# A change to a kernel

A Trainium2 kernel in raw Bass. Each change is traced through the code before it is run; then its result is given, and at the end why.

## The inputs

From the reference program:

~~~python
D_MODEL = 2048
BATCH = 1
SEQ = 256
DEPTH = 1
POOL_WIDTH = D_MODEL // 2
POOL_WINDOWS = (2, 4, 8, 16)
POOL_GROUP = POOL_WIDTH // len(POOL_WINDOWS)
LRU_WIDTH = D_MODEL // 2
LRU_HEADS = 8
LRU_HEAD_DIM = LRU_WIDTH // LRU_HEADS
CONV_WIDTH = 4
LRU_C = 8.0
MIX_WIDTH = POOL_WIDTH + LRU_WIDTH
IN_PROJ_WIDTH = POOL_WIDTH + 2 * LRU_WIDTH
PEER_HEADS = 8
PEER_N_KEYS = 128
PEER_N_EXPERTS = PEER_N_KEYS * PEER_N_KEYS
PEER_D_KEY = 256
PEER_HALF = PEER_D_KEY // 2
PEER_TOPK = 16
PEER_CHUNK = 128
EPS = 1e-6
CHUNK = 64
Q_BLOCK = 128
SB_HEADS = 8
SB_HEAD_DIM = 128
D_SB = SB_HEADS * SB_HEAD_DIM
D_CONV = D_MODEL // 2
CONV_WIDTH_2 = 31
D_FF = 4 * D_MODEL
IN_SPLITS = (D_SB, D_SB, D_SB, D_CONV, D_CONV, D_MODEL, D_MODEL)
D_IN = sum(IN_SPLITS)
_drawn_inputs = setup_inputs
def setup_inputs(seed=0):
    out = dict(first_inputs(seed))
    for name, value in second_inputs(seed + 1).items():
        if name != "x":
            out[name + "_2"] = value
    return out
def setup_inputs(seed=0):
    import zlib
    import numpy as np
    out = dict(_drawn_inputs(seed))
    spreads = {}
    factors = {'pool_b': 3.428,
     'gate_a_b': 22.026,
     'gate_x_b': 21.4,
     'g_pre_mix_2': 3.081,
     'g_conv_ln_2': 46.533,
     'b_conv_ln_2': 44.447,
     'g_post_mix_2': 10.321,
     'g_pre_mlp_2': 32.573,
     'g_post_mlp_2': 62.31,
     'b_in_2': 4.02,
     'b_dw_2': 5.443}
    for name, (base, spread) in spreads.items():
        noise = np.random.default_rng([zlib.crc32(name.encode()), seed]).standard_normal(out[name].shape)
        drawn = base * np.exp(spread * noise) if base else spread * noise
        out[name] = __import__('jax').numpy.asarray(drawn.astype(out[name].dtype))
    for name, factor in factors.items():
        out[name] = (out[name] * factor).astype(out[name].dtype)
    return out
~~~

## The kernel

This version passes the check below. Parts that the changes do not touch are left out, as marked.

~~~python
from contextlib import ExitStack
import concourse.bass as bass
from concourse import mybir
from concourse.alu_op_type import AluOpType as ALU
F32 = mybir.dt.float32
F32R = mybir.dt.float32r
U32 = mybir.dt.uint32
ACT = mybir.ActivationFunctionType
AX = mybir.AxisListType
T = 256
NRAW = 3
NW = 5
HALF = 8 * 128
TAPS = 31
COLS = [("g1", 16), ("pool_b", 8), ("pool_scale", 8), ("conv_w", 32), ("conv_b", 8), ("gab", 8), ("gxb", 8),
        ("lam", 8), ("g2", 16), ("gf", 16), ("gpm", 16), ("b_in", 72), ("w_dw", 8 * TAPS), ("b_dw", 8),
        ("gcl", 8), ("bcl", 8), ("gpost", 16), ("gpmlp", 16), ("gpostmlp", 16), ("eps", 1), ("eps16", 1)]
COL0 = {}
NCOL = 0
for _n, _c in COLS:
    COL0[_n] = NCOL
    NCOL += _c
CI, CTRI, CONE, CIOTA, CRC, CEND = 0, 128, 256, 384, 512, 576
N = 544
LX, PL, GT, OT, WQ = 0, 8, 16, 24, 40
UB = [56, 72] + [120 + 32 * c for c in range(6)]
VB = [88, 104] + [136 + 32 * c for c in range(6)]
F0, SG, MG, YO = 312, 352, 384, 400
M0 = 416
UPB = [M0 + 32 * c for c in range(4)]
DNB = [M0 + 16 + 32 * c for c in range(4)]
PAIRS = (VB[0], M0)
OUT_ORDER = (6, 7, 4, 5, 2, 3, 0, 1)
POOL_G = (3, 2, 1, 0)
# ... lines 35 to 62 left out
STAGE = [stage_of(u) for u in range(N)]
HALVES = []
# ... lines 65 to 69 left out
NH = len(HALVES)
POS = [[0, 0] for _ in range(N)]
for _h, (_u, _p) in enumerate(HALVES):
    POS[_u][_p] = _h
BANK = [u + max(0, min(u, YO) - MG) for u in range(N + 1)]
SCALED = []
# ... lines 76 to 79 left out
TSQ = []
_n = 0
for _u in range(N):
    TSQ.append(_n)
    _n += {"gt": 1, "ot": 1, "wq": 1, "u": 1, "gb": 1, "ga": 1, "qkv": 1, "sg": 1, "mg": 2, "up": 1}.get(STAGE[_u][0], 0)
    if _u == F0 - 1:
        NORM_TS = _n
        _n += 1
MIX = ((0, 1), (1, 2), (2, 4), (4, 6), (6, 8), (8, 10), (10, 12), (12, 14), (14, 16))
MIX_POOL = (2, 4, 6, 8)
MIX_OF = [n for n, (a, b) in enumerate(MIX) for _ in range(a, b)]
def evacuated_at(u):
    held = {0: 2, WQ: WQ + 2, F0: F0 + 3, F0 + 1: F0 + 3}
    return [w for w in range(max(0, u - 3), min(u, N)) if held.get(w, w + 1) == u]
def split_ahead(u):
    return [h for h in (2 * u + 3, 2 * u + 4) if h < NH]
MIX_D = {0: 2, 1: 4, 3: 6, 5: 8, 7: 10}
FD_OF = {0: 2, 2: 4, 3: 6, 5: 8, 6: 9, 7: 11}
FP_OF = {1: 2, 4: 4, 6: 5}
TAIL_END = [7, 13, 18, 22]
SPREAD_AT = [q for q in range(66) if q not in (16, 25)]
TOP_AT, CAND_AT = {}, {}
for _u in range(WQ + 4, WQ + 22):
    if _u >= WQ + 6 and _u % 2 == 0:
        CAND_AT[(_u - WQ - 6) // 2] = len(TOP_AT) + len(CAND_AT)
# ... lines 105 to 108 left out
DW_READY = {u: sum(w in range(F0 + 1, SG, 5) for v in range(F0, u + 1) for w in evacuated_at(v)) for u in range(F0, MG)}
def build(nc, ins, out):
    ctx = ExitStack()
    with ctx:
        def sb(name, shape, dt=F32):
            return ctx.enter_context(nc.sbuf_tensor(name, shape, dt))
        def ps(name):
            return ctx.enter_context(nc.psum_tensor(name, [128, 512], F32))
        def sem(name):
            return ctx.enter_context(nc.semaphore(name))
        def region(nbytes, name, *layouts):
            out = {}
            for layout in layouts:
                with ExitStack() as c:
                    for n, shape, dt in layout:
                        out[n] = c.enter_context(nc.sbuf_tensor(n, shape, dt))
            sb(name, [128, nbytes // 4])
            return out
        raw = [sb(f"raw{i}", [128, HALF]) for i in range(NRAW)]
        hi = [sb(f"hi{i}", [128, 8, 128], F32R) for i in range(NW)]
        lo = [sb(f"lo{i}", [128, 8, 128], F32R) for i in range(NW)]
        ZA = sb("ZA", [128, 16, 512], F32R)
        X = sb("X", [128, 16, T])
# ... lines 132 to 169 left out
        R1, R2, R3 = (sb(f"R{i}", [128, T]) for i in range(3))
# ... lines 171 to 174 left out
        GB = [ps(f"G{i}") for i in range(4)]
        MB = [ps(f"M{i}") for i in range(4)]
        scr = nc.dram_tensor("g_scratch", [8, 128, T * 16], F32, kind="Internal").ap()
        ident, tri, ones, iota = (con[:, c:c + 128] for c in (CI, CTRI, CONE, CIOTA))
        iota16 = con[:, CIOTA:CIOTA + 16]
        ZB, Y, S1, O, CV, A1, Gc = zb["ZB"], ry["Y"], zb["S1"], ry["O"], ry["CV"], rr["A1"], rr["Gc"]
# ... lines 181 to 188 left out
        UC = [rr[f"UC{i}"] for i in range(5)]
        SGS, SGC = rr["SGS"], rr["SGC"]
        def C(name, i=0):
            return col[:, COL0[name] + i:COL0[name] + i + 1]
        def over(r, n):
            return r[:, :].unsqueeze(1).broadcast_to([128, n, T])
# ... lines 195 to 201 left out
        s_hi, s_lo, s_mm, s_low, s_join, s_scl = (
            sem(n) for n in ("s_hi", "s_lo", "s_mm", "s_low", "s_join", "s_scl"))
# ... lines 204 to 207 left out
        s_mean, s_root, s_rcp, s_sqr, s_acc = (sem(n) for n in ("s_mean", "s_root", "s_rcp", "s_sqr", "s_acc"))
# ... lines 209 to 223 left out
        s_ucp, s_sgl, s_glu, s_dw, s_qkv, s_vtm, s_vt, s_qk, s_zt, s_spx, s_spm1, s_spk, s_trm, s_tri, s_msk, s_ex, s_avm, s_av = (
            sem(n) for n in ("s_ucp", "s_sgl", "s_glu", "s_dw", "s_qkv", "s_vtm", "s_vt", "s_qk", "s_zt", "s_spx", "s_spm1", "s_spk", "s_trm", "s_tri", "s_msk", "s_ex", "s_avm", "s_av"))
        s_sig, s_lns, s_lnu, s_lnc, s_lnq, s_lnt, s_lnx, s_sil = (
            sem(n) for n in ("s_sig", "s_lns", "s_lnu", "s_lnc", "s_lnq", "s_lnt", "s_lnx", "s_sil"))
        s_mg, s_u, s_yg, s_pmd, s_pmp, s_rsd, s_rsp, s_rsq, s_rss, s_rn = (
            sem(n) for n in ("s_mg", "s_u", "s_yg", "s_pmd", "s_pmp", "s_rsd", "s_rsp", "s_rsq", "s_rss", "s_rn"))
        s_rl, s_dy, s_yd, s_fd, s_fp = (
            sem(n) for n in ("s_rl", "s_dy", "s_yd", "s_fd", "s_fp"))
        def weights(u, p):
            st, i, c = STAGE[u]
            ks = range(8 * p, 8 * p + 8)
            if st == "lx":
                return ins["w_in"][8 + i, p], ZA, ks
            if st == "pl":
                return ins["w_in"][2 * POOL_G[i // 2] + i % 2, p], ZA, ks
            if st == "gt":
                return ins["w_in"][16 + i, p], ZA, ks
            if st == "ot":
                return ins["w_out"][i, p], ZB, ks if p else OUT_ORDER
            if st == "wq":
                return ins["wq"][i, p], ZA, ks
            if st == "u":
                return ins["pu"][16 * c + i, p], ZA, ks
            if st == "v":
                return ins["pv"][i, 2 * c + p], ZB, ks
            if st == "gb":
                return ins["w_in2"][32 + i, p], ZA, ks
            if st == "ga":
                return ins["w_in2"][24 + i, p], ZA, ks
            if st == "qkv":
                return ins["w_in2"][8 * c + i, p], ZA, ks
            if st == "sg":
                return ins["w_in2"][40 + 16 * c + i, p], ZA, ks
            if st == "mg":
                return ins["w_sc"][i, p], ZB, ks
            if st == "yo":
                return ins["w_o"][i, p], ZA, ks
            if st == "up":
                return ins["w_up"][16 * c + i, p], ZA, ks
            return ins["w_down"][i, 2 * c + p], ZB, ks
        def done(u, p=1):
            return POS[u][p] + 1
        xcut = (0, 1, 5, 10, 16)
        def spread_seq(k, v):
            return 2 * k + v + (k >= 8) + (k >= 12)
        def sync_program(sp_):
            for h, (u, p) in enumerate(HALVES):
                if h >= NRAW:
                    sp_.wait_ge(s_lo, h - NRAW + 1)
                sp_.dma_start(raw[h % NRAW][:, :], weights(u, p)[0]).then_inc(s_raw[h % NRAW], 16)
            for n in range(8):
                if n in (1, 4, 6):
                    sp_.wait_ge(s_fp, FP_OF[n])
                else:
                    sp_.wait_ge(s_fd, FD_OF[n])
                sp_.dma_start(out[:, 2 * n:2 * n + 2, :], X[:, 2 * n:2 * n + 2, :]).then_inc(s_out, 16)
            sp_.wait_ge(s_out, 128)
        def tensor_program(pe):
            def operand_ready(u, k):
                st, i, c = STAGE[u]
                if u == LX:
                    pe.wait_ge(s_zx, k + 1)
                elif u == OT and k < 8:
                    pe.wait_ge(s_zp, OUT_ORDER.index(k) + 1)
                elif u == OT:
                    pe.wait_ge(s_zg, k - 7)
# ... lines 290 to 307 left out
            def weights_ready(h):
                pe.wait_ge(s_lo, h + 1)
            def bank_free(b):
                if b >= 4:
                    pe.wait_ge(s_join, b - 3)
            def product(u, p, n, k, G, first, last):
                w = POS[u][p] % NW
                Z = weights(u, p)[1]
                pe.matmul(G[:, 0:512], hi[w][:, k % 8, :], Z[:, k, :], start=first, stop=False, skip_group_check=True)
                m = pe.matmul(G[:, 0:256], lo[w][:, k % 8, :], Z[:, k, 0:256], start=False, stop=last, skip_group_check=True)
                if n == 7:
                    m.then_inc(s_mm, 1)
            def half(u, p):
                apart = STAGE[u][0] == "mg"
                b = BANK[u] + (p if apart else 0)
                weights_ready(POS[u][p])
                if apart or p == 0:
                    bank_free(b)
                for n, k in enumerate(weights(u, p)[2]):
                    operand_ready(u, k)
                    product(u, p, n, k, GB[b % 4], n == 0 and (apart or p == 0), n == 7 and (apart or p == 1))
            def pair(u):
                for w in (u, u + 1):
                    bank_free(BANK[w])
                for p in range(2):
                    for w in (u, u + 1):
                        weights_ready(POS[w][p])
                    for n, k in enumerate(range(8 * p, 8 * p + 8)):
                        operand_ready(u, k)
                        for w in (u, u + 1):
                            product(w, p, n, k, GB[BANK[w] % 4], p == 0 and n == 0, p == 1 and n == 7)
            def total(m, a, b=None, sem_a=None, sem_b=None):
                pe.wait_ge(*sem_a)
                t = pe.matmul(MB[m][:, 0:256], ones, a[:, :], start=True, stop=b is None, skip_group_check=True)
                if b is not None:
                    pe.wait_ge(*sem_b)
                    t = pe.matmul(MB[m][:, 0:256], ones, b[:, :], start=False, stop=True, skip_group_check=True)
                return t
            def gates(j):
                M = MB[(j + 1) % 4]
                if j == 0:
                    pe.wait_ge(s_gaw, 16)
                    pe.wait_ge(s_gxw, 16)
                if j >= 4:
                    pe.wait_ge(s_sg, 2 * j - 6)
                pe.wait_ge(s_cv, 4 * j + 4)
                pe.matmul(M[:, 0:256], ry["gaw"][:, j, :], XC[:, j, :], start=True, stop=True, skip_group_check=True)
                pe.matmul(M[:, 256:512], ry["gxw"][:, j, :], XC[:, j, :], start=True, stop=True,
                          skip_group_check=True).then_inc(s_gate, 1)
            def pool_dense(n):
                g, M, d = POOL_G[n], MB[(n + 1) % 4], upab[(POOL_G[n] + 1) % 2]
                if n == 0:
                    pe.wait_ge(s_poolw, 16)
                    pe.wait_ge(s_sg, 16)
                pe.wait_ge(s_tail, TAIL_END[n])
                for mi in range(2):
                    for ki in range(2):
                        t = pe.matmul(M[:, 256 * mi:256 * mi + 256], ry["poolw"][:, g, ki, 128 * mi:128 * mi + 128],
                                      d[:, ki, 16:272], start=ki == 0, stop=ki == 1, skip_group_check=True)
                t.then_inc(s_pmm, 1)
            def scores(i):
                M, S = MB[(14 + i) % 4], tS[TSQ[WQ + i] % 4]
# ... lines 370 to 380 left out
            def spread(k):
# ... lines 382 to 385 left out
                for v in range(2):
                    q = spread_seq(k, v)
                    M = MB[q % 4]
# ... lines 389 to 398 left out
            def turn(m, src, ready, *free):
                if free:
                    pe.wait_ge(*free)
                pe.wait_ge(*ready)
                pe.transpose(MB[m][:, 0:128], src, ident).then_inc(s_tr, 1)
            def attention(a, step):
# ... lines 405 to 423 left out
                if step == 2:
                    pe.wait_ge(s_spk, a + 1)
                    pe.wait_ge(s_vt, a + 1)
                    for n in range(2):
                        M, S = MB[(3, 0)[n]], sp[a % 2]
# ... lines 429 to 432 left out
                if step == 3:
                    pe.wait_ge(s_ex, a + 1)
                    pe.wait_ge(s_zt, 2 * a + 1)
                    M, Z = MB[1], zs[a % 2]
# ... lines 437 to 443 left out
            for u in range(N + 1):
# ... lines 445 to 490 left out
                    if 0 <= u - (F0 + 10 * a + 11) < 4:
                        attention(a, u - (F0 + 10 * a + 11))
                if u == SG + 16:
                    total(2, R1, None, (s_lns, 1)).then_inc(s_mean, 1)
                if u == SG + 20:
                    total(3, acc[0], None, (s_lnt, 1)).then_inc(s_mean, 1)
                if u == M0 + 10:
                    total(2, acc[0], None, (s_rss, 1)).then_inc(s_mean, 1)
        def walk(u, evac, prep):
            units, halves = evacuated_at(u), split_ahead(u)
            if u == M0:
                halves = []
            if len(units) > 1:
                for h in halves[:1]:
                    prep(h)
                for n, w in enumerate(units[:-1]):
                    for part in (1, 2, 3):
                        evac(w, part)
                    if n == 0:
                        for h in halves[1:]:
                            prep(h)
                halves = []
            if units:
                evac(units[-1], 1)
            for h in halves[:1]:
                prep(h)
            if units:
                evac(units[-1], 2)
            for h in halves[1:]:
                prep(h)
            if units:
                evac(units[-1], 3)
        def scalar_program(act):
            def prep(h):
                r, w = h % NRAW, h % NW
                act.wait_ge(s_raw[r], 16 * (h // NRAW + 1))
                if h >= NW:
                    act.wait_ge(s_mm, h - NW + 1)
                act.activation(hi[w][:, :, :], raw[r][:, :].rearrange("p (k n) -> p k n", k=8), ACT.Copy).then_inc(s_hi, 1)
            def low(u, n=0):
                b = BANK[u] + n
                act.wait_ge(s_mm, done(u, 0 if STAGE[u][0] == "mg" and n == 0 else 1))
                if b >= 3:
                    act.wait_ge(s_join, b - 2)
                act.activation(tA[b % 3][:, :], GB[b % 4][:, 256:512], ACT.Copy).then_inc(s_low, 1)
            def evac(u, part):
                st, i, c = STAGE[u]
                b = tS[TSQ[u] % 4]
                if part == 1:
                    if u == M0 - 1:
                        prep(2 * M0 + 3)
                    low(u)
                if st == "gt" and part == 2:
                    act.wait_ge(s_scl, SCALED[u])
                    act.activation(b[:, :], b[:, :], ACT.Gelu_apprx_tanh).then_inc(s_gel, 1)
                if st == "gt" and part == 3:
                    if i == 0:
                        act.wait_ge(s_scan, 8)
                    act.wait_ge(s_gm, i + 1)
                    act.activation(ZB[:, 8 + i, 0:256], b[:, :], ACT.Copy).then_inc(s_zgh, 1)
                if st == "ot" and part == 1:
                    act.wait_ge(s_xa, i + 1)
                    if i >= 3:
                        act.wait_ge(s_acc, i - 2)
                    act.activation((tQ[(i - 1) % 2] if i else acc[0])[:, :], X[:, i, :], ACT.Square).then_inc(s_sqr, 1)
                if st == "ot" and part == 3:
                    act.activation(ZA[:, i, 0:256], X[:, i, :], ACT.Copy, scale=C("g2", i)).then_inc(s_zhh, 1)
                if st == "u" and c < 2 and part == 3:
                    if i == 0 and c == 0:
# ... lines 560 to 562 left out
                    act.wait_ge(s_scl, SCALED[u])
                    act.activation((A1 if c else Y)[:, i, :], b[:, :], ACT.Gelu_apprx_tanh).then_inc(s_ag, 1)
                if st == "u" and c >= 2 and part == 2:
                    act.wait_ge(s_scl, SCALED[u])
                    act.activation(b[:, :], b[:, :], ACT.Gelu_apprx_tanh).then_inc(s_gl2, 1)
                if st == "u" and c >= 2 and part == 3:
                    act.wait_ge(s_gm2, 16 * (c - 2) + i + 1)
                    act.wait_ge(s_mm, done(VB[c - 1] + 15, i // 8))
                    act.activation(ZB[:, i, 0:256], b[:, :], ACT.Copy).then_inc(s_zuh, 1)
                if st == "v" and c == 7 and part == 2:
                    act.wait_ge(s_join, BANK[u] + 1)
                    if i >= 2:
                        act.wait_ge(s_acc, 2 * i + 12)
                    act.activation((tQ[0] if i else acc[0])[:, :], X[:, i, :], ACT.Square).then_inc(s_sqr, 1)
                    act.activation(X[:, i, :], X[:, i, :], ACT.Copy, scale=C("gf", i)).then_inc(s_xg, 1)
                    if i >= 2:
# ... lines 579 to 604 left out
                if st == "yo" and part == 1:
# ... lines 606 to 612 left out
                    if i == 15:
                        act.activation(U2[:, i, :], Y[:, i, :], ACT.Copy, scale=gpp[:, i:i + 1]).then_inc(s_u, 1)
                        act.wait_ge(s_mean, 7)
                        act.wait_ge(s_lnx, 1)
                        act.activation(R2[:, :], MB[0][:, 0:256], ACT.Sqrt, scale=1.0 / 2048, bias=C("eps")).then_inc(s_root, 1)
                        post_mix()
                if st == "yo" and part == 2:
                    if i < 15:
                        act.activation(U2[:, i, :], Y[:, i, :], ACT.Copy, scale=gpp[:, i:i + 1]).then_inc(s_u, 1)
                        act.wait_ge(s_xs, i + 1)
                        act.activation(U1[:, i, :], X[:, i, :], ACT.Copy, scale=C("gpmlp", i)).then_inc(s_u, 1)
                    if i == 14:
                        act.wait_ge(s_xs, 16)
                        act.activation(U1[:, 15, :], X[:, 15, :], ACT.Copy, scale=C("gpmlp", 15)).then_inc(s_u, 1)
                    act.activation(Y[:, i, :], Y[:, i, :], ACT.Copy, scale=C("gpost", i)).then_inc(s_yg, 1)
                if st == "up" and part == 3:
                    act.wait_ge(s_rl, 16 * c + i + 1)
                    if c and i == 0:
                        act.wait_ge(s_mm, done(DNB[c - 1] + 15))
                    act.activation(ZB[:, i, 0:256], b[:, :], ACT.Copy).then_inc(s_zfh, 1)
                if st == "dn" and c == 3 and part == 2:
                    act.wait_ge(s_join, BANK[u] + 1)
                    if i >= 2:
                        act.wait_ge(s_acc, min(i, 15) + 59)
                    act.activation(tQ[i % 2][:, :], Y[:, i, :], ACT.Square).then_inc(s_sqr, 1)
                    act.activation(Y[:, i, :], Y[:, i, :], ACT.Copy, scale=C("gpostmlp", i)).then_inc(s_yd, 1)
                    if i == 15:
                        act.wait_ge(s_mean, 9)
                        act.activation(R1[:, :], MB[3][:, 0:256], ACT.Sqrt, scale=1.0 / 2048, bias=C("eps")).then_inc(s_root, 1)
            def post_mix():
                act.wait_ge(s_mm, done(M0 - 1))
                for n, (a, b) in enumerate(MIX):
                    if n in MIX_POOL:
                        act.wait_ge(s_pmp, 2 * MIX_POOL.index(n) + 2)
                    else:
                        act.wait_ge(s_pmd, MIX_D[n])
                    act.activation(ZA[:, a:b, 0:256], U2[:, a:b, :], ACT.Copy).then_inc(s_zrh, 1)
                    if n == 6:
                        prep(2 * M0 + 4)
            def gate_split(c, part):
                B = A1 if c else Y
                for n in range(4 * part, 4 * part + 4):
# ... lines 655 to 660 left out
                    else:
                        act.wait_ge(s_mm, done(VB[0] + 15, part))
                        act.wait_ge(s_gta, 8 + n // 2 + 1)
                    act.activation(ZB[:, 2 * n:2 * n + 2, 0:256], B[:, 2 * n:2 * n + 2, :], ACT.Copy).then_inc(s_zah, 1)
            def gates(j):
                M = MB[(j + 1) % 4]
                act.wait_ge(s_gate, j + 1)
                if j == 0:
                    act.wait_ge(s_fs, 2)
                act.activation(rg[:, j, :], M[:, 0:256], ACT.Sigmoid, bias=C("gab", j)).then_inc(s_sg, 1)
                act.activation(ig[:, j, :], M[:, 256:512], ACT.Sigmoid, bias=C("gxb", j)).then_inc(s_sg, 1)
            def pool_split(n):
                for mi in range(2):
                    act.wait_ge(s_pd, 2 * n + mi + 1)
                    act.activation(ZB[:, 2 * POOL_G[n] + mi, 0:256], tQ[mi][:, :], ACT.Copy).then_inc(s_zph, 1)
            def decay(j0):
                for j in range(j0, j0 + 4):
                    act.wait_ge(s_sg, 2 * j + 2)
                    act.wait_ge(s_spd, 4)
                    act.activation(S1[:, j, :], rg[:, j, :], ACT.Tanh, scale=sp4[:, 2, j:j + 1]).then_inc(s_dec, 1)
                    act.activation(rg[:, j, :], rg[:, j, :], ACT.Exp, scale=sp4[:, 1, j:j + 1]).then_inc(s_dec, 1)
            def turned(n, m, dst, src=None):
                act.wait_ge(s_tr, n)
                act.activation(dst, MB[m][:, 0:128], ACT.Copy).then_inc(s_turn, 1)
            def gate_one_hot(k):
                act.wait_ge(s_ohb, k + 1)
                if k == 0:
                    act.wait_ge(s_turn, 4)
                if k == 16:
                    act.wait_ge(s_turn, 6)
                for n in range(4):
                    act.activation(oB[k % 2][:, n, :], oB[k % 2][:, n, :], ACT.Copy,
                                   scale=IJG[:, 2, 8 * k + n:8 * k + n + 1]).then_inc(s_oga, 1)
            def spread(k):
                c, s = 8 * k, (k // 2) % 2
                S = stg[s]
# ... lines 697 to 707 left out
            def load_g(c, part=None):
                c0, c1 = (0, T) if part is None else (128 * part, 128 * part + 128)
                act.dma_start(Gc[:, c0:c1, :].rearrange("p c j -> p (c j)"),
                              scr[c][:, 16 * c0:16 * c1]).then_inc(s_gc if part is None else s_gh[part], 16)
# ... lines 712 to 872 left out
        def vector_program(dve):
            def prep(h):
                r, w = h % NRAW, h % NW
                dve.wait_ge(s_hi, h + 1)
                dve.tensor_tensor(lo[w][:, :, :], raw[r][:, :].rearrange("p (k n) -> p k n", k=8),
                                  hi[w][:, :, :].bitcast(F32), ALU.subtract).then_inc(s_lo, 1)
            def join(u, dst, n=0):
                b = BANK[u] + n
                dve.wait_ge(s_low, b + 1)
                dve.tensor_tensor(dst, GB[b % 4][:, 0:256], tA[b % 3][:, :], ALU.add).then_inc(s_join, 1)
# ... lines 883 to 904 left out
            def evac(u, part):
# ... lines 906 to 967 left out
                if st == "up" and part == 2:
                    dve.wait_ge(s_join, BANK[u] + 1)
                    dve.scalar_tensor_tensor(out=b[:, :], in0=b[:, :], scalar=0.0, in1=b[:, :], op0=ALU.max,
                                             op1=ALU.mult).then_inc(s_rl, 1)
                if st == "up" and part == 3:
                    dve.wait_ge(s_zfh, 16 * c + i + 1)
                    dve.tensor_tensor(ZB[:, i, 256:512], b[:, :], ZB[:, i, 0:256].bitcast(F32),
                                      ALU.subtract).then_inc(s_zf, 1)
                if st == "dn" and part == 1:
                    if c:
                        dve.wait_ge(s_dy, 16 * (c - 1) + i + 1)
                    elif i == 0:
                        dve.wait_ge(s_rss, 1)
                    join(u, Y[:, i, :])
                if u == N - 1 and part == 2:
                    dve.wait_ge(s_root, 7)
                    dve.reciprocal(R1[:, :], R1[:, :]).then_inc(s_rcp, 1)
            def post_mix():
                def lows(n):
                    a, b = MIX[n]
                    dve.wait_ge(s_zrh, n + 1)
                    dve.tensor_tensor(ZA[:, a:b, 256:512], U2[:, a:b, :], ZA[:, a:b, 0:256].bitcast(F32),
                                      ALU.subtract).then_inc(s_zr, 1)
                dve.wait_ge(s_root, 6)
                for n, (a, b) in enumerate(MIX):
                    if n not in MIX_POOL:
                        dve.tensor_tensor(U1[:, a:b, :], U1[:, a:b, :], over(R2, b - a), ALU.mult).then_inc(s_pmd, 1)
                        dve.wait_ge(s_pmd, MIX_D[n] - 1)
                        dve.tensor_tensor(U2[:, a:b, :], U2[:, a:b, :], U1[:, a:b, :], ALU.add).then_inc(s_pmd, 1)
                    if n:
                        lows(n - 1)
                    if n == 6:
                        prep(2 * M0 + 4)
                lows(8)
# ... lines 1002 to 1024 left out
            def pool_dense(n):
                M = MB[(n + 1) % 4]
                dve.wait_ge(s_pmm, n + 1)
                for mi in range(2):
                    k = 2 * POOL_G[n] + mi
                    dve.tensor_scalar(tQ[mi][:, :], M[:, 256 * mi:256 * mi + 256], C("pool_b", k), C("pool_scale", k),
                                      ALU.add, ALU.mult).then_inc(s_pd, 1)
                for mi in range(2):
                    k = 2 * POOL_G[n] + mi
                    dve.wait_ge(s_zph, 2 * n + mi + 1)
                    dve.tensor_tensor(ZB[:, k, 256:512], tQ[mi][:, :], ZB[:, k, 0:256].bitcast(F32),
                                      ALU.subtract).then_inc(s_zp, 1)
            def top16(srcs, vals, idxs, width, sem_, at, last):
                R = [mr[t][:, 0:width] for t in range(2)]
# ... lines 1039 to 1052 left out
            def route(i):
                h, s = divmod(i, 2)
                M = MB[(14 + i) % 4]
                dve.wait_ge(s_key, i + 1)
                top16([M[:, 128 * t:128 * t + 128] for t in range(2)], [Vk[:, t, h, s, :] for t in range(2)],
                      [Ik[:, t, h, s, :] for t in range(2)], 128, s_top, 6 * TOP_AT[i], s_route)
            def cand(h):
                dve.wait_ge(s_cand, 4 * h + 4)
                top16([cd[h % 2][:, t, :] for t in range(2)], [TS[:, t, 16 * h:16 * h + 16] for t in range(2)],
                      [TP[:, t, 16 * h:16 * h + 16] for t in range(2)], 64, s_top, 6 * CAND_AT[h], s_ctop)
# ... lines 1063 to 1066 left out
                def step(o, x, s, y, op0, op1, after):
                    dve.wait_ge(s_dga, after)
                    dve.scalar_tensor_tensor(out=o, in0=x, scalar=s, in1=y, op0=op0, op1=op1).then_inc(s_dga, 1)
# ... lines 1070 to 1087 left out
            def match(n):
                t, half = divmod(n, 2)
                e3 = eqs[n % 2][:, :, :, :].rearrange("p h k a -> p (h k) a")
                io = iota16.unsqueeze(1).broadcast_to([128, 128, 16])
                if n == 0:
                    dve.wait_ge(s_dga, 16)
                if n >= 2:
                    dve.wait_ge(s_sel, n - 1)
                dve.tensor_tensor(e3, sel[:, half, t, :].unsqueeze(2).broadcast_to([128, 128, 16]), io,
                                  ALU.is_equal).then_inc(s_eq, 1)
            def pick(n):
                t, half = divmod(n, 2)
                dve.wait_ge(s_eq, n + 1)
                dve.wait_ge(s_if, 2)
                rows = If[:, t, 4:8, half, :].unsqueeze(2).broadcast_to([128, 4, 16, 16])
                eq = eqs[n % 2]
                dve.tensor_tensor(eq[:, 4:8, :, :], eq[:, 4:8, :, :], rows, ALU.mult).then_inc(s_pkd, 1)
            def gathered(n):
                t, half = divmod(n, 2)
                e3 = eqs[n % 2][:, :, :, :].rearrange("p h k a -> p (h k) a")
                dve.wait_ge(s_pkp, n + 1)
                dve.wait_ge(s_pkd, n + 1)
                if t:
                    dve.wait_ge(s_tr, (1, 3)[half])
                dve.tensor_reduce(tpf[:, half, :], e3, AX.X, ALU.add).then_inc(s_sel, 1)
# ... lines 1113 to 1125 left out
            def one_hot(k):
                io = iota.unsqueeze(1).broadcast_to([128, 8, 128])
                if k == 0:
                    dve.wait_ge(s_turn, 4)
                if k == 16:
                    dve.wait_ge(s_turn, 6)
                if k >= 2:
                    dve.wait_ge(s_spm, 2 * k - 2)
                dve.tensor_tensor(oB[k % 2][:, :, :], io, IJG[:, 1, 8 * k:8 * k + 8].unsqueeze(2).broadcast_to([128, 8, 128]),
                                  ALU.is_equal).then_inc(s_ohb, 1)
                dve.tensor_tensor(oA[k % 2][:, :, :], io, IJG[:, 0, 8 * k:8 * k + 8].unsqueeze(2).broadcast_to([128, 8, 128]),
                                  ALU.is_equal).then_inc(s_oha, 1)
            def gate_split(c, part):
                B = A1 if c else Y
                for n in range(4 * part, 4 * part + 4):
                    dve.wait_ge(s_zah, 8 * c + n + 1)
                    dve.tensor_tensor(ZB[:, 2 * n:2 * n + 2, 256:512], B[:, 2 * n:2 * n + 2, :],
                                      ZB[:, 2 * n:2 * n + 2, 0:256].bitcast(F32), ALU.subtract).then_inc(s_za, 1)
            def depthwise(first, count):
                for x in range(first, min(first + count, 8 * TAPS)):
                    j, k = divmod(x, TAPS)
                    b, w = UC[j % 5], C("w_dw", 8 * k + j)
                    if k == 0:
                        dve.wait_ge(s_glu, j + 1)
                        dve.tensor_scalar(CV[:, j, :], b[:, 0:256], w, C("b_dw", j), ALU.mult, ALU.add).then_inc(s_dw, 1)
                    else:
                        dve.wait_ge(s_dw, x)
                        dve.scalar_tensor_tensor(out=CV[:, j, :], in0=b[:, k:k + 256], scalar=w, in1=CV[:, j, :],
                                                 op0=ALU.mult, op1=ALU.add).then_inc(s_dw, 1)
# ... lines 1155 to 1180 left out
            for u in range(N + 1):
# ... lines 1182 to 1269 left out
                if u == SG + 16:
                    dve.wait_ge(s_mean, 5)
                    dve.tensor_scalar(R1[:, :], MB[2][:, 0:256], 1.0 / 1024, None, ALU.mult).then_inc(s_lnu, 1)
                if u == SG + 17:
                    dve.wait_ge(s_lnu, 1)
                    dve.tensor_tensor(CV[:, :, :], CV[:, :, :], over(R1, 8), ALU.subtract).then_inc(s_lnc, 1)
                if u == SG + 19:
                    dve.wait_ge(s_lnq, 1)
                    dve.wait_ge(s_glu, 8)
                    dve.tensor_reduce(acc[0][:, :], O[:, :, :].rearrange("p k t -> p t k"), AX.X, ALU.add).then_inc(s_lnt, 1)
                if u == SG + 20:
                    dve.wait_ge(s_root, 5)
                    dve.reciprocal(R1[:, :], R1[:, :]).then_inc(s_rcp, 1)
                if u == SG + 21:
                    dve.wait_ge(s_rcp, 5)
                    dve.tensor_tensor(CV[:, :, :], CV[:, :, :], over(R1, 8), ALU.mult).then_inc(s_lnx, 1)
                if u in (SG + 23, SG + 24):
                    for j in range(4 * (u - SG - 23), 4 * (u - SG - 23) + 4):
# ... lines 1288 to 1290 left out
                if u == M0 + 2:
                    dve.reciprocal(R1[:, :], R2[:, :]).then_inc(s_rcp, 1)
                if M0 + 3 <= u < M0 + 7:
                    n = u - M0 - 3
                    k = slice(4 * n, 4 * n + 4)
                    dve.wait_ge(s_rcp, 6)
                    dve.wait_ge(s_yg, 4 * n + 4)
                    dve.tensor_tensor(Y[:, k, :], Y[:, k, :], over(R1, 4), ALU.mult).then_inc(s_rsd, 1)
                    if n == 3:
                        dve.wait_ge(s_rsd, 4)
                        dve.tensor_tensor(X[:, k, :], X[:, k, :], Y[:, k, :], ALU.add).then_inc(s_rsd, 1)
                if u == M0 + 9:
                    dve.wait_ge(s_rsq, 4)
                    dve.tensor_reduce(acc[0][:, :], Y[:, :, :].rearrange("p k t -> p t k"), AX.X, ALU.add).then_inc(s_rss, 1)
                if u == M0 + 10:
                    dve.wait_ge(s_mean, 8)
                    dve.tensor_scalar(R3[:, :], MB[2][:, 0:256], 1.0 / 2048, C("eps"), ALU.mult, ALU.add).then_inc(s_rn, 1)
                    dve.tensor_tensor(R2[:, :], R2[:, :], R2[:, :], ALU.mult).then_inc(s_rn, 1)
                    dve.wait_ge(s_rn, 2)
                    dve.tensor_tensor(R3[:, :], R3[:, :], R2[:, :], ALU.mult).then_inc(s_rn, 1)
                    dve.wait_ge(s_rn, 3)
                    dve.scalar_tensor_tensor(out=R3[:, :], in0=R3[:, :], scalar=C("eps16"), in1=R3[:, :], op0=ALU.mult,
                                             op1=ALU.mult).then_inc(s_rn, 1)
            dve.wait_ge(s_yd, 16)
            dve.wait_ge(s_rcp, 7)
            for n in range(8):
                k = slice(2 * n, 2 * n + 2)
                if n not in (1, 4):
                    dve.tensor_tensor(Y[:, k, :], Y[:, k, :], over(R1, 2), ALU.mult).then_inc(s_fd, 1)
                if n not in (1, 4, 6):
                    dve.wait_ge(s_fd, FD_OF[n] - 1)
                    dve.tensor_tensor(X[:, k, :], X[:, k, :], Y[:, k, :], ALU.add).then_inc(s_fd, 1)
        def pool_program(pool):
            def scale(u, b, R):
                pool.wait_ge(s_join, BANK[u] + 1)
                pool.tensor_tensor(b, b, R[:, :], ALU.mult).then_inc(s_scl, 1)
            def evac(u, part):
                st, i, c = STAGE[u]
                q = TSQ[u]
                b = tS[q % 4]
                if st == "lx" and part == 1:
                    if i == 0:
                        pool.wait_ge(s_rcp, 1)
                    scale(u, XL[i % 2][:, 3:259], R1)
                if st == "pl" and part == 1:
# ... lines 1336 to 1342 left out
                if st == "ot" and part == 1:
                    pool.wait_ge(s_join, BANK[u] + 1)
                    pool.tensor_tensor(X[:, i, :], b[:, :], X[:, i, :], ALU.add).then_inc(s_xa, 1)
                    if i:
# ... lines 1347 to 1350 left out
                if st in ("wq", "u", "gb", "ga", "qkv", "sg") and part == 1:
                    if u == WQ:
                        pool.wait_ge(s_rcp, 2)
                    if u == F0:
                        pool.wait_ge(s_rc, 1)
# ... lines 1356 to 1361 left out
                if st == "v" and part == 1:
                    t = tA[BANK[u] % 3]
                    pool.wait_ge(s_low, BANK[u] + 1)
                    pool.tensor_tensor(t[:, :], t[:, :], X[:, i, :], ALU.add).then_inc(s_vx, 1)
                if st == "v" and c == 7 and part == 2 and i:
# ... lines 1367 to 1371 left out
                if st == "mg" and part == 1:
                    pool.wait_ge(s_join, BANK[u] + 1)
                    pool.wait_ge(s_sig, 2 * i + 1)
                    pool.tensor_tensor(b[:, :], b[:, :], SGS[:, i, :], ALU.mult).then_inc(s_mg, 1)
                if st == "mg" and part == 2:
                    t = tS[(q + 1) % 4]
                    pool.wait_ge(s_join, BANK[u] + 2)
                    pool.wait_ge(s_sig, 2 * i + 2)
                    pool.tensor_tensor(t[:, :], t[:, :], SGC[:, i, :], ALU.mult).then_inc(s_mg, 1)
# ... lines 1381 to 1387 left out
                if u == M0 - 1 and part == 1:
                    pool.wait_ge(s_root, 6)
                    for n in MIX_POOL:
                        a, e = MIX[n]
                        pool.tensor_tensor(U1[:, a:e, :], U1[:, a:e, :], over(R2, e - a), ALU.mult).then_inc(s_pmp, 1)
                        pool.wait_ge(s_pmp, 2 * MIX_POOL.index(n) + 1)
                        pool.tensor_tensor(U2[:, a:e, :], U2[:, a:e, :], U1[:, a:e, :], ALU.add).then_inc(s_pmp, 1)
                if st == "dn" and c and part == 1:
                    t = tA[BANK[u] % 3]
                    pool.wait_ge(s_low, BANK[u] + 1)
                    pool.tensor_tensor(t[:, :], t[:, :], Y[:, i, :], ALU.add).then_inc(s_dy, 1)
                if st == "dn" and c == 3 and part == 2:
                    if i == 0:
                        pool.wait_ge(s_rn, 4)
# ... lines 1402 to 1406 left out
            def gate_a(c, j0, part=None):
                B = A1 if c else Y
                k = slice(j0, j0 + 4)
                t = slice(0, T) if part is None else slice(128 * part, 128 * part + 128)
                pool.wait_ge(s_ag, 16 * c + j0 + 4)
                if part is None:
                    pool.wait_ge(s_gc, 16)
                else:
                    pool.wait_ge(s_gh[part], 16)
                pool.tensor_tensor(B[:, k, t], B[:, k, t], Gc[:, t, k].rearrange("p c j -> p j c"), ALU.mult).then_inc(s_gta, 1)
# ... lines 1417 to 1424 left out
            for u in range(N + 1):
# ... lines 1426 to 1476 left out
                if u == F0 + 2:
                    b = tS[NORM_TS % 4]
                    pool.wait_ge(s_rcp, 3)
                    pool.tensor_tensor(b[:, :], R3[:, :], R3[:, :], ALU.mult).then_inc(s_nfp, 1)
                    pool.wait_ge(s_rcp, 4)
                    pool.tensor_tensor(R2[:, :], b[:, :], R3[:, :], ALU.mult).then_inc(s_rc, 1)
                if F0 + 4 <= u < F0 + 20:
                    m = u - F0 - 4
                    pool.wait_ge(s_zi, 16)
                    pool.tensor_tensor(X[:, m, :], X[:, m, :], R3[:, :], ALU.mult).then_inc(s_xs, 1)
                for a in range(4):
                    if u == F0 + 10 * a + 12:
                        S = sp[a % 2]
# ... lines 1490 to 1494 left out
                    if u == F0 + 10 * a + 13:
                        Z = zs[a % 2]
# ... lines 1497 to 1501 left out
                if M0 + 3 <= u < M0 + 6:
                    n = u - M0 - 3
                    k = slice(4 * n, 4 * n + 4)
                    pool.wait_ge(s_rsd, n + 1)
                    pool.tensor_tensor(X[:, k, :], X[:, k, :], Y[:, k, :], ALU.add).then_inc(s_rsp, 1)
            pool.wait_ge(s_yd, 16)
            pool.wait_ge(s_rcp, 7)
            for n in (1, 4, 6):
                k = slice(2 * n, 2 * n + 2)
                if n == 6:
                    pool.wait_ge(s_fd, FD_OF[6])
                else:
                    pool.tensor_tensor(Y[:, k, :], Y[:, k, :], over(R1, 2), ALU.mult).then_inc(s_fp, 1)
                    pool.wait_ge(s_fp, FP_OF[n] - 1)
                pool.tensor_tensor(X[:, k, :], X[:, k, :], Y[:, k, :], ALU.add).then_inc(s_fp, 1)
        block = ctx.enter_context(nc.Block())
        @block.sync
        def _(e):
            sync_program(e)
        @block.scalar
        def _(e):
            scalar_program(e)
        @block.vector
        def _(e):
            vector_program(e)
        @block.gpsimd
        def _(e):
            pool_program(e)
        @block.tensor
        def _(e):
            tensor_program(e)
def _gemm(w):
    K, N = w.shape
    return w.reshape(K // 1024, 8, 128, N // 128, 128).transpose(3, 0, 2, 1, 4).reshape(N // 128, K // 1024, 128, 1024)
# ... lines 1536 to 1545 left out
    before = (i[:, None] < i[None, :]).astype(f)
# ... lines 1547 to 1550 left out
def kernel(**inputs):
# ... lines 1552 to 1555 left out
    def cols(a):
        return a.reshape(-1, 128).T
# ... lines 1558 to 1585 left out
    for name, a in arrays.items():
        a = np.ascontiguousarray(a)
        given[f"in_{name}"] = a
        aps[name] = nc.dram_tensor(f"in_{name}", a.shape, mybir.dt.from_np(a.dtype), kind="ExternalInput").ap()
    out = nc.dram_tensor("out_0", (128, 16, 256), F32, kind="ExternalOutput").ap()
# ... lines 1591 to 1595 left out
~~~

## The check

Each version is built for the chip and then run in the instruction-level simulator with its race detector on. The run must end, and the outputs must be finite and agree with the reference within bounds. A version can fail by a data race, a semaphore race, a deadlock, NaN or inf, wrong values, a read of memory that it has not written, or a refusal by the build. The simulator fills memory that was never written with NaN and refuses most reads of bytes that still belong to an earlier tile.

## Change 1, to the kernel above

~~~diff
--- before.py
+++ after.py
@@ -94,8 +94,8 @@
 def split_ahead(u):
     return [h for h in (2 * u + 3, 2 * u + 4) if h < NH]
 MIX_D = {0: 2, 1: 4, 3: 6, 5: 8, 7: 10}
-FD_OF = {0: 2, 2: 4, 3: 6, 5: 8, 6: 9, 7: 11}
-FP_OF = {1: 2, 4: 4, 6: 5}
+OUT_D, OUT_P = (0, 1, 2, 3, 4, 5), (6, 7)
+OUT_PAIRS = (0, 1, 6, 2, 3, 7, 4, 5)
 TAIL_END = [7, 13, 18, 22]
 SPREAD_AT = [q for q in range(66) if q not in (16, 25)]
 TOP_AT, CAND_AT = {}, {}
@@ -227,8 +227,8 @@
             sem(n) for n in ("s_sig", "s_lns", "s_lnu", "s_lnc", "s_lnq", "s_lnt", "s_lnx", "s_sil"))
         s_mg, s_u, s_yg, s_pmd, s_pmp, s_rsd, s_rsp, s_rsq, s_rss, s_rn = (
             sem(n) for n in ("s_mg", "s_u", "s_yg", "s_pmd", "s_pmp", "s_rsd", "s_rsp", "s_rsq", "s_rss", "s_rn"))
-        s_rl, s_dy, s_yd, s_fd, s_fp = (
-            sem(n) for n in ("s_rl", "s_dy", "s_yd", "s_fd", "s_fp"))
+        s_rl, s_dy, s_yd, s_rps, s_fm, s_fd, s_fp = (
+            sem(n) for n in ("s_rl", "s_dy", "s_yd", "s_rps", "s_fm", "s_fd", "s_fp"))
         def weights(u, p):
             st, i, c = STAGE[u]
             ks = range(8 * p, 8 * p + 8)
@@ -271,11 +271,11 @@
                 if h >= NRAW:
                     sp_.wait_ge(s_lo, h - NRAW + 1)
                 sp_.dma_start(raw[h % NRAW][:, :], weights(u, p)[0]).then_inc(s_raw[h % NRAW], 16)
-            for n in range(8):
-                if n in (1, 4, 6):
-                    sp_.wait_ge(s_fp, FP_OF[n])
+            for n in OUT_PAIRS:
+                if n in OUT_P:
+                    sp_.wait_ge(s_fp, 2 * OUT_P.index(n) + 2)
                 else:
-                    sp_.wait_ge(s_fd, FD_OF[n])
+                    sp_.wait_ge(s_fd, OUT_D.index(n) + 1)
                 sp_.dma_start(out[:, 2 * n:2 * n + 2, :], X[:, 2 * n:2 * n + 2, :]).then_inc(s_out, 16)
             sp_.wait_ge(s_out, 128)
         def tensor_program(pe):
@@ -313,7 +313,11 @@
             def product(u, p, n, k, G, first, last):
                 w = POS[u][p] % NW
                 Z = weights(u, p)[1]
-                pe.matmul(G[:, 0:512], hi[w][:, k % 8, :], Z[:, k, :], start=first, stop=False, skip_group_check=True)
+                if u == N - 1:
+                    pe.matmul(G[:, 0:256], hi[w][:, k % 8, :], Z[:, k, 0:256], start=first, stop=False, skip_group_check=True)
+                    pe.matmul(G[:, 0:256], hi[w][:, k % 8, :], Z[:, k, 256:512], start=False, stop=False, skip_group_check=True)
+                else:
+                    pe.matmul(G[:, 0:512], hi[w][:, k % 8, :], Z[:, k, :], start=first, stop=False, skip_group_check=True)
                 m = pe.matmul(G[:, 0:256], lo[w][:, k % 8, :], Z[:, k, 0:256], start=False, stop=last, skip_group_check=True)
                 if n == 7:
                     m.then_inc(s_mm, 1)
@@ -494,7 +498,7 @@
                     total(2, R1, None, (s_lns, 1)).then_inc(s_mean, 1)
                 if u == SG + 20:
                     total(3, acc[0], None, (s_lnt, 1)).then_inc(s_mean, 1)
-                if u == M0 + 10:
+                if u == M0 + 12:
                     total(2, acc[0], None, (s_rss, 1)).then_inc(s_mean, 1)
         def walk(u, evac, prep):
             units, halves = evacuated_at(u), split_ahead(u)
@@ -539,7 +543,8 @@
                 if part == 1:
                     if u == M0 - 1:
                         prep(2 * M0 + 3)
-                    low(u)
+                    if u < N - 1:
+                        low(u)
                 if st == "gt" and part == 2:
                     act.wait_ge(s_scl, SCALED[u])
                     act.activation(b[:, :], b[:, :], ACT.Gelu_apprx_tanh).then_inc(s_gel, 1)
@@ -639,6 +644,8 @@
                     if i == 15:
                         act.wait_ge(s_mean, 9)
                         act.activation(R1[:, :], MB[3][:, 0:256], ACT.Sqrt, scale=1.0 / 2048, bias=C("eps")).then_inc(s_root, 1)
+                        act.wait_ge(s_rcp, 7)
+                        act.activation(R2[:, :], MB[2][:, 0:256], ACT.Copy).then_inc(s_rps, 1)
             def post_mix():
                 act.wait_ge(s_mm, done(M0 - 1))
                 for n, (a, b) in enumerate(MIX):
@@ -973,7 +980,10 @@
                     dve.wait_ge(s_zfh, 16 * c + i + 1)
                     dve.tensor_tensor(ZB[:, i, 256:512], b[:, :], ZB[:, i, 0:256].bitcast(F32),
                                       ALU.subtract).then_inc(s_zf, 1)
-                if st == "dn" and part == 1:
+                if u == N - 1 and part == 1:
+                    dve.wait_ge(s_mm, done(u))
+                    dve.tensor_tensor(Y[:, i, :], GB[BANK[u] % 4][:, 0:256], Y[:, i, :], ALU.add).then_inc(s_join, 1)
+                if st == "dn" and u < N - 1 and part == 1:
                     if c:
                         dve.wait_ge(s_dy, 16 * (c - 1) + i + 1)
                     elif i == 0:
@@ -981,7 +991,7 @@
                     join(u, Y[:, i, :])
                 if u == N - 1 and part == 2:
                     dve.wait_ge(s_root, 7)
-                    dve.reciprocal(R1[:, :], R1[:, :]).then_inc(s_rcp, 1)
+                    dve.reciprocal(MB[2][:, 0:256], R1[:, :]).then_inc(s_rcp, 1)
             def post_mix():
                 def lows(n):
                     a, b = MIX[n]
@@ -1302,7 +1312,7 @@
                 if u == M0 + 9:
                     dve.wait_ge(s_rsq, 4)
                     dve.tensor_reduce(acc[0][:, :], Y[:, :, :].rearrange("p k t -> p t k"), AX.X, ALU.add).then_inc(s_rss, 1)
-                if u == M0 + 10:
+                if u == M0 + 13:
                     dve.wait_ge(s_mean, 8)
                     dve.tensor_scalar(R3[:, :], MB[2][:, 0:256], 1.0 / 2048, C("eps"), ALU.mult, ALU.add).then_inc(s_rn, 1)
                     dve.tensor_tensor(R2[:, :], R2[:, :], R2[:, :], ALU.mult).then_inc(s_rn, 1)
@@ -1313,13 +1323,16 @@
                                              op1=ALU.mult).then_inc(s_rn, 1)
             dve.wait_ge(s_yd, 16)
             dve.wait_ge(s_rcp, 7)
-            for n in range(8):
-                k = slice(2 * n, 2 * n + 2)
-                if n not in (1, 4):
-                    dve.tensor_tensor(Y[:, k, :], Y[:, k, :], over(R1, 2), ALU.mult).then_inc(s_fd, 1)
-                if n not in (1, 4, 6):
-                    dve.wait_ge(s_fd, FD_OF[n] - 1)
-                    dve.tensor_tensor(X[:, k, :], X[:, k, :], Y[:, k, :], ALU.add).then_inc(s_fd, 1)
+            for n in range(len(OUT_D) + 1):
+                if n < len(OUT_D):
+                    k = slice(2 * OUT_D[n], 2 * OUT_D[n] + 2)
+                    P = MB[n % 2][:, :].rearrange("p (k t) -> p k t", k=2)
+                    dve.tensor_tensor(P, Y[:, k, :], over(MB[2][:, 0:256], 2), ALU.mult).then_inc(s_fm, 1)
+                if n:
+                    k = slice(2 * OUT_D[n - 1], 2 * OUT_D[n - 1] + 2)
+                    P = MB[(n - 1) % 2][:, :].rearrange("p (k t) -> p k t", k=2)
+                    dve.wait_ge(s_fm, n)
+                    dve.tensor_tensor(X[:, k, :], X[:, k, :], P, ALU.add).then_inc(s_fd, 1)
         def pool_program(pool):
             def scale(u, b, R):
                 pool.wait_ge(s_join, BANK[u] + 1)
@@ -1392,7 +1405,7 @@
                         pool.tensor_tensor(U1[:, a:e, :], U1[:, a:e, :], over(R2, e - a), ALU.mult).then_inc(s_pmp, 1)
                         pool.wait_ge(s_pmp, 2 * MIX_POOL.index(n) + 1)
                         pool.tensor_tensor(U2[:, a:e, :], U2[:, a:e, :], U1[:, a:e, :], ALU.add).then_inc(s_pmp, 1)
-                if st == "dn" and c and part == 1:
+                if st == "dn" and c and u < N - 1 and part == 1:
                     t = tA[BANK[u] % 3]
                     pool.wait_ge(s_low, BANK[u] + 1)
                     pool.tensor_tensor(t[:, :], t[:, :], Y[:, i, :], ALU.add).then_inc(s_dy, 1)
@@ -1505,14 +1518,11 @@
                     pool.wait_ge(s_rsd, n + 1)
                     pool.tensor_tensor(X[:, k, :], X[:, k, :], Y[:, k, :], ALU.add).then_inc(s_rsp, 1)
             pool.wait_ge(s_yd, 16)
-            pool.wait_ge(s_rcp, 7)
-            for n in (1, 4, 6):
+            pool.wait_ge(s_rps, 1)
+            for m, n in enumerate(OUT_P):
                 k = slice(2 * n, 2 * n + 2)
-                if n == 6:
-                    pool.wait_ge(s_fd, FD_OF[6])
-                else:
-                    pool.tensor_tensor(Y[:, k, :], Y[:, k, :], over(R1, 2), ALU.mult).then_inc(s_fp, 1)
-                    pool.wait_ge(s_fp, FP_OF[n] - 1)
+                pool.tensor_tensor(Y[:, k, :], Y[:, k, :], over(R2, 2), ALU.mult).then_inc(s_fp, 1)
+                pool.wait_ge(s_fp, 2 * m + 1)
                 pool.tensor_tensor(X[:, k, :], X[:, k, :], Y[:, k, :], ALU.add).then_inc(s_fp, 1)
         block = ctx.enter_context(nc.Block())
         @block.sync
~~~

### Trace

**Step 1. Hunks in order.**
- Constants: `FD_OF`/`FP_OF` become `OUT_D`, `OUT_P`, `OUT_PAIRS`.
- Semaphores: `s_rps` and `s_fm` are added.
- Sync: the output DMAs follow `OUT_PAIRS` and wait on `s_fp` or `s_fd`.
- `product`: for u = 543, both hi products go to `G[:, 0:256]`.
- PE: `total(2, acc[0])` moves from M0+10 to M0+12.
- ACT: `low` is skipped for 543; `R2` is copied from `MB[2]`, incrementing `s_rps`.
- DVE: unit 543 adds `GB[3]` to `Y[:, 15]`; the reciprocal goes to `MB[2]`; the R3 block moves to M0+13; the tail uses `MB[0]`, `MB[1]` and `MB[2]`.
- Pool: `s_dy` is skipped for 543; the tail uses R2 on pairs 6 and 7.

**Step 2. Matmuls of the last unit.** `BANK[543]` = 543 + 16 = 559, so the bank is `GB[3]`. The first matmul with `start=first` clears the bits and writes columns 0:256. The second has `start=False` and adds `hi * Zlo` on the same columns; the third adds `lo * Zhi`. The three terms are the ones formerly joined. `m` is still the last matmul and increments `s_mm` once per half. `done(543)` = 1088, the total number of halves, and matmuls complete in program order according to the Trainium skill's TensorE page. The sum is complete when DVE reads it.

**Step 3. Removing `low`, `s_dy` and the join.** Does a count go missing? `s_low` ends at 559 and `s_dy` at 47. The printed waits for the 560th and 48th belong to unit 543 and are gone. `s_join` is still raised by the new DVE add, reaching 560, which ACT requires through `act.wait_ge(s_join, BANK[u] + 1)`. The counts agree.

**Step 4. `Y[:, 15]` before the new add.** DVE wrote it at unit 511, where `s_join` reached 528. Units 512 onward make DVE wait for 529 or more in `up` part 2. Pool's read of it for unit 511 was covered by `s_dy` 32. The add takes one PSUM input and one SBUF input, which is legal. ACT squares and scales the result after `s_join` 560.

**Step 5. The moved mean.** DVE raises `s_rss` at M0+9; PE waits for it at M0+12 and raises `s_mean` to 8; DVE waits for 8 at M0+13. PE's input halves through M0+12 are split at earlier values of u. Pool needs `s_rn` 4 only at unit 528. Does another printed writer touch R2, R3 or `MB[2]` between 426 and 429? None does. The loop has more slack than before and no cycle appears.

**Step 6. The reciprocal in PSUM.** `dve.reciprocal(MB[2][:, 0:256], R1[:, :])` writes fp32, which the Trainium skill's PSUM page allows. It waits for `s_root` 7, hence for the ACT write of R1. The last PE write into `MB[2]` was covered by `s_mean` 8, and the final mean is read from `MB[3]`. No PE write meets it.

**Step 7. R2 as the copy's destination.** DVE read R2 in the `s_rn` block and waited for `s_rn` 3 afterward, before raising `s_rcp` to 7. Pool's reads of R2 ended with `s_pmp` 8, for which ACT waited in `post_mix`. ACT writes R2 after `act.wait_ge(s_rcp, 7)`; Pool reads R2 after `s_rps` 1. The bytes are ordered, and Pool touches no PSUM.

**Step 8. DVE tail arithmetic.** With n = 0, `MB[0] = Y[0:2] * recip`, `s_fm` = 1. With n = 1, `MB[1]` gets pair 1, then DVE waits for `s_fm` 1 and adds `MB[0]` to `X[0:2]`, `s_fd` = 1. With n = 2, `MB[0]` is rewritten by the same in-order engine after that read. With n = 6, only the last add remains, after `s_fm` 6, giving `s_fd` 6. The shape [128, 2, 256] fills 2 KiB. Each instruction has one PSUM input: `over(MB[2])` in the multiply and P in the add. ACT's read of `MB[0]` ended before `s_root` 6, which DVE waited for. `MB[1]` was last used in attention, whose lines are partly left out.

**Step 9. Pool tail and outputs.** Pool does Y, wait 1, X (count 2), Y, wait 3, X (count 4). `OUT_PAIRS` names 0 to 7 once each, so `s_out` reaches 128. Pool's pairs are X 12:16, last written by DVE well before `s_rcp` 7; the chain DVE to `s_rcp`, ACT, `s_rps` orders them. The values and counts hold.

**Step 10. Which engines use bank `MB[2]` after `s_rcp` 7?** ACT executes

`act.wait_ge(s_rcp, 7)`
`act.activation(R2[:, :], MB[2][:, 0:256], ACT.Copy).then_inc(s_rps, 1)`

while DVE executes

`dve.wait_ge(s_yd, 16)`
`dve.wait_ge(s_rcp, 7)`
`dve.tensor_tensor(P, Y[:, k, :], over(MB[2][:, 0:256], 2), ALU.mult)`

Could `s_yd` order them? ACT's sixteenth increment comes at `i == 15` before its wait for `s_mean` 9 and before the copy, so it does not cover the copy. `s_rps` is waited for by Pool alone. `s_fm` is waited for by DVE alone. Nothing puts ACT's read before or after DVE's first multiply. Both are released by the same increment, and the multiply streams 512 elements while ACT reads 256, on all four quadrants of one bank.

**Step 11. Does it matter that both only read?** The bytes do not conflict, so an overlap test on bytes alone would stay silent. The Trainium skill's PSUM page, however, says that two engines in one bank and quadrant at once raise `PSUM_COLLISION`, reads against reads included, and that colliding readers mostly get wrong data. The hardware does not arbitrate. The old tail read R1 in SBUF from both DVE and Pool, where no such rule applies, so this exposure is new.

**Step 12. Weighing.** Matmul terms, counts, operand legality, R2 reuse and output order close. The remaining fault is the unordered ACT and DVE access to `MB[2]` released by `s_rcp` 7, nearly certain to overlap. The forecast is a PSUM bank conflict reported as a data race; the doubt is whether the detector treats two reads of a bank as a conflict.

Verdict before the run: it fails with a data race (chance of passing: 39 in 100).

### Result

The version failed with a data race.

~~~text
PsumBankConflict: PSUM bank conflict (core 0): Activation READ(M2) and the earlier DVE READ(M2) both use PSUM bank 6, partitions 0-31, and nothing orders them: the earlier instruction is DVE instruction #2722 and engine Activation is only synchronized with DVE instructions through #2720.
Prior Instruction I-14788 : DVE TensorTensor out=[dt.float32@M1_set:[[512, 128], [1, 512]]] in=[dt.float32@Y_set+512:[[4096, 128], [1, 512]], dt.float32@M2_set:[[512, 128], [0, 2], [1, 256]]] op=AluOpType.mult  update:S[s_fm]++1
Current Instruction I-9113 : ACT Activation wait:S[s_rcp]>=7 out=[dt.float32@R1_set:[[256, 128], [1, 256]]] in=[dt.float32@M2_set:[[512, 128], [1, 256]], 0, 1, 0] func=ActivationFunctionType.Copy  update:S[s_rps]++1
~~~

## Trying a fix

Step 10 found this: the message's bank 6 is `MB[2]`, its prior DVE line is the first tail multiply (`s_fm`), and its current ACT line is the copy raising `s_rps`. DVE must await `s_rps` 1; later multiplies are then ordered too.

~~~diff
--- before.py
+++ after.py
@@ -1324,4 +1324,5 @@
             dve.wait_ge(s_yd, 16)
             dve.wait_ge(s_rcp, 7)
+            dve.wait_ge(s_rps, 1)
             for n in range(len(OUT_D) + 1):
                 if n < len(OUT_D):
~~~

ACT's copy now finishes before DVE reads `MB[2]`. It needs only `s_rcp` 7, raised by DVE before the tail, so no cycle forms, and `s_rps` reaches 1 with no later increment. `MB[0]` and `MB[1]` are used by DVE alone in the printed tail. Left-out attention lines could still hide an unordered earlier use of `MB[1]`, and values were not reached before the stop. Both risks look small. Chance of passing: 90 in 100.

The patched version failed with a data race.

~~~text
RaceCondition: Single-core race (core 0)
WRITE(M0) without proper synchronization with prior op READ(M0) which is DVE instruction #2723, but this WRITE is only synchronized with DVE instructions through #2721.
Prior Instruction I-14791 : DVE TensorTensor wait:S[s_fm]>=1 out=[dt.float32@X_set:[[4096, 128], [1, 512]]] in=[dt.float32@X_set:[[4096, 128], [1, 512]], dt.float32@M0_set:[[512, 128], [1, 512]]] op=AluOpType.add  update:S[s_fd]++1
Current Instruction I-14792 : DVE TensorTensor out=[dt.float32@M0_set:[[512, 128], [1, 512]]] in=[dt.float32@Y_set+1024:[[4096, 128], [1, 512]], dt.float32@M2_set:[[512, 128], [0, 2], [1, 256]]] op=AluOpType.mult  update:S[s_fm]++1
~~~

### A second try, on top of the first

The first fault is gone: the bank conflict in `MB[2]` no longer shows, and one it hid appears. The prior line is DVE #2723, the add at n = 1, which waits for `s_fm` 1, reads `MB[0]` and raises `s_fd` to 1. The current line is the multiply at n = 2, which writes pair 2's product into `MB[0]`, since n % 2 is 0 again. It waits for nothing, and the wait for `s_fm` 1 covers only the first multiply, #2721. Step 8 trusted queue order for this reuse. The change's two-bank loop set it off. Each multiply from n = 2 on needs `s_fd` at n - 1, the count left by the add that read the same bank. A wait inside the loop mends n = 2 to 5, `MB[1]` included.

~~~diff
--- before.py
+++ after.py
@@ -1329,4 +1329,6 @@
                     k = slice(2 * OUT_D[n], 2 * OUT_D[n] + 2)
                     P = MB[n % 2][:, :].rearrange("p (k t) -> p k t", k=2)
+                    if n >= 2:
+                        dve.wait_ge(s_fd, n - 1)
                     dve.tensor_tensor(P, Y[:, k, :], over(MB[2][:, 0:256], 2), ALU.mult).then_inc(s_fm, 1)
                 if n:
~~~

The adds at n = 1 to 4 raise `s_fd` to 1 to 4, exactly what the multiplies at n = 2 to 5 await, so every rewrite follows its bank's last read and no wait precedes its own increment. The final add at n = 6 rewrites no bank. Sync still sees `s_fd` reach 6. What remains is a later hidden fault in Pool's tail, the output DMAs or the values; the printed counts and slices speak against it. Chance of passing: 91 in 100.

The patched version passed the check.

The run confirms that both waits suffice for the check; the patched version was not run on a chip. In the first try, "the first tail multiply" is false: output `M1` and input `Y_set+512` belong to the n = 1 multiply. The patch cures both faults and keeps the change. The multiplies now wait for ACT's copy, and each multiply from n = 2 on also waits for the add before it. The second wait answers the race detector; no printed run shows whether a chip needs it.

## Why change 1 failed

The deciding rule comes from the message and the Trainium skill's PSUM page: two engines on one bank and quadrant must be ordered, even for two reads. Before the change the shared reciprocal was in SBUF, in `R1`, where that rule does not apply.

The second rule is the race detector's: queue order on DVE does not by itself order a write after an earlier DVE read of the same bytes. The write must come after an explicit drain or after a wait that covers the read: a wait for the read's own increment, or for one that is ordered after the read. The old tail needed no such wait for its products, because each pair's product stayed in its own slice of `Y`; two banks shared by six pairs are rewritten.

On a chip, overlapping accesses by two engines to one bank and quadrant raise `PSUM_COLLISION` and colliding readers mostly get wrong data; the failing version was not run there.

The trace in hindsight. The forecast was right. Step 10 decided it, by showing that `s_rcp` 7 releases both readers and that neither `s_yd` nor `s_rps` orders them. It follows the n = 0 multiply, while the message names the n = 1 multiply, with the same missing order. Step 11 supplied the rule that two reads conflict, and the result settles the doubt in step 12 about whether the detector counts two reads of a bank.

The recount agrees: bank index 559, `s_low` 559, `s_dy` 47, `s_join` 560, `s_fd` 6, `s_out` 128. Step 8 left the reuse of `MB[0]` to "the same in-order engine". The first try's run shows that the check does not accept this, and the patched version adds `dve.wait_ge(s_fd, n - 1)` there. Step 12 is therefore false where it calls the access to `MB[2]` "the remaining fault": the unordered reuse of the two product banks was a second one. Step 8's clearance of `MB[1]` rests on attention lines partly left out; no run reported a race on it.

To carry over. When a change moves a shared value from SBUF into PSUM, list every engine that touches that bank and quadrant and check that a semaphore orders each pair on different engines, two reads included. One increment that releases both readers does not order them. Where the change also reuses a buffer in turn, check that each rewrite comes after a wait for a count raised by the last read or by something ordered after it, even on one engine, where an explicit drain serves too.
